# A change to a kernel

A Trainium2 kernel in raw Bass. Each change is traced through the code before it is run; then its result is given, and at the end why.

## The inputs

From the reference program:

~~~python
D_MODEL = 1024
BATCH = 1
SEQ = 256
DEPTH = 2
EPS = 1e-6
ROPE_THETA = 10000.0
NEG_INF = -1e30
D_FF = 2816
N_BRANCH = 3
MIX_WIDTH = 512
MLA_HEADS = 8
MLA_Q_RANK = 256
MLA_KV_RANK = 128
MLA_NOPE = 64
MLA_ROPE = 32
MLA_V = 64
MLA_QK = MLA_NOPE + MLA_ROPE
ATTN_BLOCK_Q = 128
GDN_HEADS = 4
GDN_DK = 128
GDN_DV = 128
GDN_CONV = 4
GDN_CHUNK = 64
MOBA_HEADS = 8
MOBA_DH = 64
MOBA_BLOCK = 256
MOBA_TOPK = 3
MOBA_QCHUNK = 64
IN_SPLITS = (
    MLA_Q_RANK,
    MLA_KV_RANK,
    MLA_ROPE,
    GDN_HEADS * GDN_DK,
    GDN_HEADS * GDN_DK,
    GDN_HEADS * GDN_DV,
    GDN_HEADS,
    GDN_HEADS,
    GDN_HEADS * GDN_DV,
    3 * MOBA_HEADS * MOBA_DH,
    N_BRANCH * D_MODEL,
)
D_IN = sum(IN_SPLITS)
SC_GROUPS = 8
SC_WIDTH = 512
SC_WIDTH_CONV = 3
CF_GROUPS = 8
CF_WIDTH = 512
CF_WIDTH_CONV = 31
EV_IN = 3 * SC_WIDTH + 2 * CF_WIDTH
EV_OUT_IN = SC_WIDTH + CF_WIDTH
LRU_HEADS = 8
LRU_WIDTH = 512
LRU_BLOCK = LRU_WIDTH // LRU_HEADS
LRU_CONV = 4
LRU_C = 8.0
def setup_inputs(seed=0):
    out = dict(first_inputs(seed))
    for name, value in second_inputs(seed + 1).items():
        if name != "x":
            out[name + "_2"] = value
    return out
def setup_inputs(seed=0):
    import zlib
    import numpy as np
    out = dict(_drawn_inputs(seed))
    spreads = {}
    factors = {'ffa_norm': 2.938,
     'mla_cq_norm': 8.0,
     'mla_ckv_norm': 8.0,
     'mla_q_norm': 8.0,
     'mla_k_norm': 8.0,
     'gdn_out_norm': 4.845,
     'moba_q_norm': 8.0,
     'moba_k_norm': 8.0,
     'ffb_norm': 3.761,
     'ev_cf_conv_b_2': 20.542,
     'ev_cf_ln_g_2': 21.388,
     'ev_cf_ln_b_2': 64.0,
     'od_lru_conv_b_2': 200.0,
     'od_lru_ba_2': 200.0,
     'od_lru_bx_2': 200.0,
     'od_q_norm_g_2': 143.672,
     'od_k_norm_g_2': 154.743,
     'ffn_conv_b_2': 64.0,
     'mix_norm_g_2': 2.86,
     'ffn_norm_g_2': 8.0,
     'od_lru_wa_2': 47.504,
     'od_lru_wx_2': 29.104,
     'od_lru_lam_2': 48.304,
     'od_lru_conv_w_2': 8.0}
    for name, (base, spread) in spreads.items():
        noise = np.random.default_rng([zlib.crc32(name.encode()), seed]).standard_normal(out[name].shape)
        drawn = base * np.exp(spread * noise) if base else spread * noise
        out[name] = jnp.asarray(drawn.astype(out[name].dtype))
    for name, factor in factors.items():
        out[name] = (out[name] * factor).astype(out[name].dtype)
    return out
~~~

## The kernel

This version passes the check below. Parts that the changes do not touch are left out, as marked.

~~~python
from contextlib import ExitStack
import numpy as np
import concourse.bass as bass
from concourse import mybir
F32 = mybir.dt.float32
F32R = mybir.dt.float32r
ACT = mybir.ActivationFunctionType
ALU = mybir.AluOpType
AX = mybir.AxisListType
PART = 128
TOK = 256
TT = TOK // PART
DM = 1024
KC = DM // PART
# ... lines 15 to 19 left out
UC = 1024
RAW = 3
SLOTS = 6
AHEAD = SLOTS - 1
# ... lines 24 to 38 left out
SMALL = QR + KVR + LR + 2 * GH
# ... lines 40 to 48 left out
def plan():
# ... lines 50 to 54 left out
    for l in range(DEPTH):
        run(("ffa", l), 3 * FT)
        run(("small", l), 4)
# ... lines 58 to 78 left out
def order():
# ... lines 80 to 83 left out
    def group(key, count, first=0):
        return [AT[key] + first + i for i in range(count)]
# ... lines 86 to 89 left out
    for l in range(DEPTH):
        ffn(("ffa", l))
        take(("small", l), group(("small", l), 4))
# ... lines 93 to 114 left out
STREAM, POS = order()
# ... lines 116 to 132 left out
CONST, N_CONST = columns(
    [("ident", 128), ("tri", 128), ("id64", 64), ("m0", 64), ("m0t", 64), ("mt", (LEVELS - 2) * 64), ("causal", 128),
     ("cosm", TT * 32), ("sinm", TT * 32), ("cosl", TT * 16), ("sinl", TT * 16), ("rows", TAP_ROWS)])
LATE, N_LATE = columns([("dneg", 9 * 128), ("wa", 512), ("wx", 512)])
def constants():
# ... lines 138 to 142 left out
    put("ident", (i == j).astype(np.float32))
# ... lines 144 to 198 left out
def build(nc, stream, params, consts, late_in, x_in, out):
    with ExitStack() as ctx:
        def sb(name, shape, dt=F32):
            return ctx.enter_context(nc.sbuf_tensor(name, shape, dt))
        def sem(name):
            return ctx.enter_context(nc.semaphore(name))
        raw = sb("raw", [PART, RAW, UC])
        w_hi = sb("w_hi", [PART, SLOTS, UC], F32R)
        w_lo = sb("w_lo", [PART, SLOTS, UC], F32R)
# ... lines 208 to 210 left out
        a_hi, a_lo = a_both[:, :, 0, :], a_both[:, :, 1, :]
# ... lines 212 to 219 left out
        ps = ctx.enter_context(nc.psum_tensor("ps", [PART, 8, 512], F32))
# ... lines 221 to 225 left out
        hi_ready, split_ready, unit_used = sem("hi_ready"), sem("split_ready"), sem("unit_used")
# ... lines 227 to 229 left out
        xg_hi, xg_ready = sem("xg_hi"), sem("xg_ready")
        x_ready, sq_ready, stat_ready, var_ready = sem("x_ready"), sem("sq_ready"), sem("stat_ready"), sem("var_ready")
        x_turned, x_tokens, turned, xg_copied, out_ready = (
            sem("x_turned"), sem("x_tokens"), sem("turned"), sem("xg_copied"), sem("out_ready"))
# ... lines 234 to 248 left out
        PE, DV, AC, PO = pe_ev[0], dve_ev[0], act_ev[0], pool_ev[0]
# ... lines 250 to 277 left out
        def const(name, i=0, n=None):
            lo, hi = CONST[name]
            return con[:, lo + i:(hi if n is None else lo + i + n)]
        ident = const("ident")
        def bank(b, lo=0, hi=512):
            return ps[:, b, lo:hi]
# ... lines 284 to 290 left out
        def turned_at(c, banks):
            return bank(banks[c // 2], (c % 2) * TOK, (c % 2 + 1) * TOK)
# ... lines 293 to 312 left out
        small = reg(12288, TT, SMALL)
# ... lines 314 to 321 left out
        hrow = [slice(0, 64), slice(64, 128)]
# ... lines 323 to 334 left out
        tabs = {"mlaq": (small[:, :, 0:32], small[:, :, 32:64]), "mlak": (small[:, :, 64:96], small[:, :, 96:128])}
        mtabs = {"mobaq": (small[:, :, 0:64], small[:, :, 64:128]), "mobak": (small[:, :, 128:192], small[:, :, 192:256])}
        kr, krA, krB = small[:, :, 384:416], small[:, :, 128:160], small[:, :, 160:192]
# ... lines 338 to 385 left out
        block = ctx.enter_context(nc.Block())
        @block.sync
        def _(sp):
# ... lines 389 to 394 left out
            def load(u):
                sp.wait_ge(split_ready, u - RAW + 1)
# ... lines 397 to 403 left out
            def load_ffn(n0):
# ... lines 405 to 408 left out
                with sp.Fori(0, FT - 4) as r:
                    for i, shift in enumerate((1, 1, -2)):
                        u = n0 + 4 + i
                        sp.wait_ge(split_ready, 3 * r + u - RAW + 1)
# ... lines 413 to 436 left out
        @block.scalar
        def _(act):
# ... lines 439 to 442 left out
                act.wait_ge(act_chain, chain[0])
            def split(u, j=0):
                if u >= UNITS:
                    return
                act.wait_ge(raw_loaded[u % RAW], 16 * (u // RAW + 1 + 2 * j))
                if u >= SLOTS:
                    act.wait_ge(unit_used, u - SLOTS + 1 + 6 * j)
                nc.scalar.activation(w_hi[:, u % SLOTS, :], raw[:, u % RAW, :], ACT.Copy).then_inc(hi_ready, 1)
            def token_squares(t, scratch):
                act.wait_ge(x_ready, 4 * t)
                for j in range(TT):
                    nc.scalar.activation(flat(scratch[:, 4 * j:4 * j + 4, :]), x[:, j, :], ACT.Square, accum_out=sc[:, j:j + 1]).then_inc(sq_ready, 1)
            def mix_norm(l, t):
                for c in range(KC):
                    act.wait_ge(turned, 8 * (t - 1) + pair_of(c))
                    nc.scalar.activation(a_hi[:, 12 + c, :], turned_at(c, MIX_TURN), ACT.Copy, scale=whole(("mix", l), c)).then_inc(xg_hi, 1)
                token_squares(t, gates)
                for i in range(-1, 1):
                    split(POS["small", l] + i + AHEAD)
                for c in range(KC):
                    act.wait_ge(xg_ready, 8 * l + pair_of(c))
# ... lines 464 to 469 stand in the diff
                if t == 0:
                    act.dma_start(raw[:, 0, :], stream[0]).then_inc(raw_loaded[0], 16)
                    for i in range(2, KC // 2):
                        act.dma_start(x_feat[:, 2 * i:2 * i + 2, :], x_in[:, 2 * i:2 * i + 2, :]).then_inc(x_loaded[i], 16)
                    act.wait_ge(consts_set, 1)
                    nc.scalar.activation(sc[:, 0:1], ones[:, 0:1], ACT.Copy)
                    split(0)
                    act.wait_ge(gain_loaded, 16)
                    for c in range(KC):
                        act.wait_ge(x_loaded[c // 2], 16)
                        nc.scalar.activation(a_hi[:, c, :], x_feat[:, c, :], ACT.Copy, scale=whole(gain, c)).then_inc(h_hi_ready, 1)
                    split(1)
                    split(2)
                    for c in range(KC):
                        nc.scalar.activation(tmp[:, c, :], x_feat[:, c, :], ACT.Square).then_inc(sq_ready, 1)
                    for u in range(3, AHEAD):
                        split(u)
                    return
                for c in range(KC):
                    act.wait_ge(turned, 8 * (t - 1) + pair_of(c))
                    nc.scalar.activation(a_hi[:, c, :], turned_at(c, TURN), ACT.Copy, scale=whole(gain, c)).then_inc(h_hi_ready, 1)
# ... lines 491 to 500 left out
            def low_half(p, u_end, j=0):
                act.wait_ge(unit_used, u_end + 6 * j)
                nc.scalar.activation(glo, ps[:, 4 + 2 * p:6 + 2 * p, TOK:512], ACT.Copy).then_inc(lo_copied, 1)
            def gu_high(F, p, used, j=0):
                act.wait_ge(gu_ready, F + 1 + 2 * j)
                if used:
                    act.wait_ge(unit_used, used + 6 * j)
# ... lines 508 to 554 left out
            def gate_tile(l, i):
                act.wait_ge(unit_used, gate_at(l, i) + 1)
                nc.scalar.activation(gates[:, i, :], bank(6 + i % 2, 0, TOK), ACT.Tanh, scale=0.5).then_inc(gate_evac, 1)
            def exp_scores(g, scale, rs=None):
                p = g % 2
                by = (lambda e, tt: scale) if rs is None else (lambda e, tt: rs[:, 8 * tt + 2 * (g % 4) + e:8 * tt + 2 * (g % 4) + e + 1])
# ... lines 561 to 573 left out
                nc.scalar.activation(a_hi[:, chunk, :], bank(4 + g % 2, 0, TOK), ACT.Copy).then_inc(o_hi, 1)
            def attention(l, kind, chunk, scale, rs=None):
                n0 = 8 * l + 4 * kind
                for j in range(4):
                    for f in FILLS[kind][j][0]:
                        if f[0] == "g" and f[1] == 9:
                            continue
                        split(fill_at(l, f) + AHEAD)
                        if f[0] == "g":
                            gate_tile(l, f[1])
                    evac_pt(n0 + j)
                    f, = FILLS[kind][j][1]
                    split(fill_at(l, f) + AHEAD)
                    if j < 3:
                        exp_scores(n0 + j + 1, scale, rs)
                    if f[0] == "g":
                        gate_tile(l, f[1])
                    o_high(n0 + j, chunk + j)
                f = LAST_FILL[kind]
                split(fill_at(l, f) + AHEAD)
                if f[0] == "g":
# ... lines 595 to 602 stand in the diff
                    i = nc.scalar.activation(small[:, j, :], bank(j, 0, SMALL), ACT.Copy, scale=sc[:, 4 + j:5 + j])
                i.then_inc(*AC.sig(l, "sm"))
                act.wait_ge(*AC.at(l, "sm"))
                nc.scalar.activation(sc[:, 40:48].rearrange("p (a b) -> p a b", b=4), small[:, :, 416:420], ACT.Tanh, scale=0.5)
                act.wait_ge(*DV.at(l, "z0"))
                link(nc.scalar.activation(sc[:, 48:56], sc[:, 32:40], ACT.Abs))
                nc.scalar.activation(sc[:, 56:60], whole(("alog", l), 0, 4), ACT.Exp)
                nc.scalar.activation(sc[:, 64:72], sc[:, 48:56], ACT.Exp, scale=-1.0).then_inc(*AC.sig(l, "spe"))
                nc.scalar.activation(csq, small[:, :, 0:384], ACT.Square).then_inc(*AC.sig(l, "csq"))
                for i in range(4):
                    split(POS["moba_q", l] + i + AHEAD)
                act.wait_ge(unit_used, POS["moba_q", l] + 4)
                for j in range(TT):
                    i = nc.scalar.activation(mqkv[:, j, :], bank(4 + j), ACT.Copy, scale=sc[:, 4 + j:5 + j])
                i.then_inc(m_ready, 1)
                def th(p):
                    act.wait_ge(conv_ready, 6 * l + p + 1)
                    nc.scalar.activation(yth[:, 2 * p:2 * p + 2, :], y[:, 2 * p:2 * p + 2, :], ACT.Tanh).then_inc(silu_th, 1)
                for p in range(6):
                    u = POS["gdn", l] + 2 * p
                    split(u + AHEAD); split(u + 1 + AHEAD)
                    act.wait_ge(unit_used, u + 2)
# ... lines 625 to 632 left out
                    if p == 1:
                        act.wait_ge(*PO.at(l, "crs"))
                        for j in range(TT):
                            nc.scalar.activation(cn[:, j, 0:QR], small[:, j, 0:QR], ACT.Copy, scale=sc[:, 228 + j:229 + j])
                            i = nc.scalar.activation(cn[:, j, QR:384], small[:, j, QR:384], ACT.Copy, scale=sc[:, 230 + j:231 + j])
# ... lines 638 to 643 left out
                def moba_copy(g):
                    act.wait_ge(unit_used, POS["moba", l] + 4 * g)
# ... lines 646 to 672 left out
                def z_tile(q):
                    act.wait_ge(unit_used, POS["z", l] + 2 * q + 2)
# ... lines 675 to 724 left out
                act.wait_ge(unit_used, u + 1)
                nc.scalar.activation(ksq, ps[:, 0:2, :], ACT.Square).then_inc(*AC.sig(l, "ksq"))
                split(u + 1 + AHEAD)
                act.wait_ge(unit_used, u + 2)
# ... lines 729 to 731 left out
                act.wait_ge(unit_used, u + 3)
# ... lines 733 to 736 left out
                turned = (("qT0", qTl[:, 0:4, :], 4, None), ("qT1", qTl[:, 4:8, :], 2, None),
# ... lines 738 to 742 left out
                for name, o, b, gain in turned:
# ... lines 744 to 752 left out
                    if gain is None:
# ... lines 754 to 827 left out
            def odd():
# ... lines 829 to 842 left out
                def dil_evac(i):
                    g, n = DIL_ORDER[i], 4 if i < 4 else 2
                    act.wait_ge(unit_used, d0 + 4 * i + n)
# ... lines 846 to 953 left out
        @block.gpsimd
        def _(pool):
# ... lines 956 to 995 left out
            for j in range(TAP_STEP):
                r, m = slice(TAP_ROWS * j, TAP_ROWS * (j + 1)), len(range(j, CFK, TAP_STEP))
# ... lines 998 to 1001 left out
            for c in range(4):
                part = slice(n_taps // 4 * c, n_taps // 4 * (c + 1))
# ... lines 1004 to 1014 left out
        @block.vector
        def _(dve):
# ... lines 1017 to 1027 left out
            def split(u, j=0):
                if u >= UNITS:
                    return
                dve.wait_ge(hi_ready, u + 1 + 6 * j)
                V.tensor_tensor(w_lo[:, u % SLOTS, :], raw[:, u % RAW, :], w_hi[:, u % SLOTS, :], ALU.subtract
                                ).then_inc(split_ready, 1)
            def update(t, units, factor, gain=None):
                for i in range(4):
                    if i < 3:
                        dve.wait_ge(bank_done, 3 * (t - 1) + i + 1)
                    else:
                        dve.wait_ge(unit_used, units)
                    V.scalar_tensor_tensor(x_quarter(i), bank(i), factor, x_quarter(i), ALU.mult, ALU.add).then_inc(x_ready, 1)
# ... lines 1041 to 1043 left out
            def store(t, units):
                for c in range(KC):
                    if c < KC - 2:
                        dve.wait_ge(bank_done, 3 * (t - 1) + c // 2 + 1)
                    else:
                        dve.wait_ge(unit_used, units)
# ... lines 1050 to 1066 left out
            def diagonals(t):
                dve.wait_ge(rs_ready, t + 1)
                V.tensor_scalar(diag[:, 0:128], ident, sc[:, 4:5], None, ALU.mult)
                V.tensor_scalar(diag[:, 128:256], ident, sc[:, 5:6], None, ALU.mult).then_inc(diag_ready, 1)
            def gained_low(t, c, gain):
# ... lines 1072 to 1075 left out
                V.scalar_tensor_tensor(a_lo[:, c, :], turned_at(c, TURN) if t else x_feat[:, c, :], whole(gain, c), a_hi[:, c, :],
                                       ALU.mult, ALU.subtract).then_inc(h_ready, 1)
            def scaled_narrow(p, u_end):
                dve.wait_ge(unit_used, u_end)
# ... lines 1080 to 1085 left out
            def mixer_low(l, t, c):
                dve.wait_ge(xg_hi, 8 * l + pair_of(c))
                V.scalar_tensor_tensor(a_lo[:, 12 + c, :], turned_at(c, MIX_TURN), whole(("mix", l), c), a_hi[:, 12 + c, :], ALU.mult, ALU.subtract
                                       ).then_inc(xg_ready, 1)
            def mix_norm(l, t):
                for c in range(KC):
                    mixer_low(l, t, c)
                for i in range(-2, 1):
                    split(POS["small", l] + i + AHEAD)
                variance(t)
                scales(t)
                def low(c):
                    dve.wait_ge(h_hi_ready, 8 * t + c + 4)
                    V.tensor_tensor(a_lo[:, c:c + 4, :], tmp[:, c:c + 4, :], a_hi[:, c:c + 4, :], ALU.subtract).then_inc(h_ready, 4)
                for c in range(KC):
                    dve.wait_ge(xg_copied, 8 * l + c + 1)
                    V.tensor_tensor(tmp[:, c, :], tmp[:, c, :], bank(7, 0, TOK), ALU.mult).then_inc(hn_ready, 1)
                    if c == 3:
                        split(POS["small", l] + 1 + AHEAD)
                    if c == 5:
                        low(0)
                split(POS["small", l] + 2 + AHEAD)
# ... lines 1108 to 1119 left out
            def gu_low(F, p, j=0):
                dve.wait_ge(gu_hi_ready, F + 1 + 2 * j)
                V.tensor_tensor(a_lo[:, 8 + p, :], gu2[:, p, :], a_hi[:, 8 + p, :], ALU.subtract).then_inc(gu_split, 1)
# ... lines 1123 to 1177 left out
            def rotate(v, heads, half_, tabs, m1, m2):
# ... lines 1179 to 1189 left out
                def sums(n, done=None):
# ... lines 1191 to 1193 left out
                    if done is None:
# ... lines 1195 to 1198 left out
            def score_max(g, scale, rs=None):
# ... lines 1200 to 1205 left out
                if rs is None:
# ... lines 1207 to 1219 left out
            def o_low(g, chunk):
                dve.wait_ge(o_hi, g + 1)
                V.tensor_tensor(a_lo[:, chunk, :], bank(4 + g % 2, 0, TOK), a_hi[:, chunk, :], ALU.subtract
                                ).then_inc(o_split, 1)
            def merge(l, i):
                n, dp = (1, 2, 0)[i // 4], i % 4
                dve.wait_ge(unit_used, POS["branch_gdn", l] + i + 1)
# ... lines 1227 to 1237 left out
            def attention(l, kind, chunk, scale, rs=None):
# ... lines 1239 to 1241 left out
                for j in range(4):
                    first, (second,) = FILLS[kind][j]
                    if j < 3:
                        normalise(n0 + j)
                    if j or kind:
                        for f in first:
# ... lines 1248 to 1252 left out
                    if kind == 0 and j == 0:
                        dve.wait_ge(*AC.at(l, "oz_hi"))
                        V.tensor_tensor(a_lo[:, 12:16, :], reg(8192, 4, TOK), a_hi[:, 12:16, :], ALU.subtract
# ... lines 1256 to 1301 left out
            def mixer(l):
                split(POS["small", l] + 3 + AHEAD)
                link(V.memset(cb[:, :, 0:3], 0.0))
                dve.wait_ge(*AC.at(l, "sm"))
                for j in range(TT):
                    i = V.tensor_tensor(sc[:, 32 + 4 * j:36 + 4 * j], small[:, j, 420:424], whole(("dtb", l), 0, 4), ALU.add)
# ... lines 1308 to 1378 left out
                for f in range(3):
                    i = V.scalar_tensor_tensor(a_lo[:, 8 + f, :], bank(6 + f // 2, (f % 2) * TOK, (f % 2 + 1) * TOK),
# ... lines 1381 to 1563 left out
                for dp in range(4):
# ... lines 1565 to 1567 left out
                    V.tensor_tensor(a_lo[:, 2 * dp:2 * dp + 2, :], msum[:, dp, :].rearrange("p (a b) -> p a b", b=TOK), a_hi[:, 2 * dp:2 * dp + 2, :],
# ... lines 1569 to 1597 left out
            def even(t):
# ... lines 1599 to 1604 left out
                for i in range(4):
                    dve.wait_ge(unit_used, n0 + 2 * i + 2)
# ... lines 1607 to 1614 left out
                def short_in(i):
                    dve.wait_ge(unit_used, n0 + 10 + 2 * i)
# ... lines 1617 to 1636 left out
                def short_out(q):
                    dve.wait_ge(unit_used, b0 + 2 + 2 * q)
# ... lines 1639 to 1641 left out
                def short_low(q):
                    dve.wait_ge(*AC2.at(0, f"ysc_hi{q}"))
                    V.tensor_tensor(a_lo[:, 8 + 2 * q:10 + 2 * q, :], o2[:, 2 * q:2 * q + 2, :], a_hi[:, 8 + 2 * q:10 + 2 * q, :],
# ... lines 1645 to 1669 left out
                tick(V.tensor_scalar(diag[:, 0:128], ident, sc[:, 276:277], None, ALU.mult))
                V.tensor_scalar(diag[:, 128:256], ident, sc[:, 277:278], None, ALU.mult).then_inc(*DV2.sig(0, "lndiag"))
# ... lines 1672 to 1693 left out
                for p in range(2):
                    dve.wait_ge(*AC2.at(0, f"o2_hi{p}"))
                    V.tensor_tensor(a_lo[:, 12 + 2 * p:14 + 2 * p, :], o2[:, 4 + 2 * p:6 + 2 * p, :], a_hi[:, 12 + 2 * p:14 + 2 * p, :],
# ... lines 1697 to 1699 left out
            def odd(t):
# ... lines 1701 to 1707 left out
                for q in range(4):
                    dve.wait_ge(unit_used, n0 + 2 * q + 2)
# ... lines 1710 to 1713 left out
                    if q < 2:
                        dve.wait_ge(lru_copy, q + 1)
                        for k in range(LK):
                            for i in (2 * q, 2 * q + 1):
                                w = whole("lruconv", LK * i + k)
                                if k == 0:
                                    n[i] = tick(V.tensor_scalar(xc[:, i, :], lx[:, i, 0:TOK], w, whole("lrubias", i), ALU.mult, ALU.add))
                                    continue
# ... lines 1722 to 1797 left out
                def part(j):
                    dve.wait_ge(unit_used, POS["od_out"] + j + 1)
# ... lines 1800 to 1818 left out
                V.tensor_tensor(a_lo[:, 8:12, :], thi, a_hi[:, 8:12, :], ALU.subtract).then_inc(*DV2.sig(0, "ylru_lo"))
# ... lines 1820 to 1838 left out
            def d_low(pair):
                dve.wait_ge(d_hi, pair + 1)
                V.tensor_tensor(a_lo[:, 12 + pair, :], bank(6, TOK * pair, TOK * (pair + 1)), a_hi[:, 12 + pair, :], ALU.subtract).then_inc(d_lo, 1)
# ... lines 1842 to 1871 left out
                    update(t, POS["ffn", i] + 3 * FT, 1.0, ("mix2", 1))
                else:
                    store(t, POS["ffn", i] + 3 * FT)
        @block.tensor
        def _(pe):
            def mm(o, a, b, start=True, stop=True, **k):
                return nc.tensor.matmul(o, a, b, start=start, stop=stop, **k)
            def first_stat():
                pe.wait_ge(consts_set, 1)
                pe.wait_ge(consts_loaded, 16)
                pe.wait_ge(sq_sum, 1)
                for q in range(2):
                    for j in range(TT):
                        i = mm(bank(5, j, j + 1), ssum[:, q, 128 * j:128 * j + 128], ones[:, 0:1], start=(q == 0 and j == 0),
                               stop=(q == 1), skip_group_check=True)
                i.then_inc(stat_ready, 1)
            def first_turn():
                pe.wait_ge(consts_loaded, 16)
                for i in range(4):
                    n, j = i // TT, i % TT
                    for c in range(4):
# ... lines 1893 to 1905 stand in the diff
            def mix_spread(l, t):
                pe.wait_ge(xg_copied, 8 * l + 8)
                pe.wait_ge(diag_ready, t + 1)
                mm(bank(7, 0, TOK), ones[:], diag[:]).then_inc(bc_ready, 1)
            def fm(u, o, j=0, t=None, middle=None, ks=range(KC)):
                s = u % SLOTS
                pe.wait_ge(split_ready, u + 1 + 6 * j)
                for k in ks:
                    if t is not None:
                        pe.wait_ge(h_ready, 8 * t + k + 1)
                    if middle and k == KC // 2:
                        middle()
                    w = slice(k * 128, (k + 1) * 128)
                    mm(o, w_hi[:, s, w], a_hi[:, k, :], start=(k == 0), stop=False)
                    mm(o, w_hi[:, s, w], a_lo[:, k, :], start=False, stop=False)
# ... lines 1921 to 1926 stand in the diff
                    pe.wait_ge(split_ready, u + q + 1 + 6 * j)
                    for k in range(KC):
                        w = slice(k * 128, (k + 1) * 128)
                        mm(bank(b + q), w_hi[:, s, w], flat(a_both[:, k, :, :]), start=(k == 0), stop=False)
                for q in range(2):
                    s = (u + q) % SLOTS
                    for k in range(KC):
                        w = slice(k * 128, (k + 1) * 128)
                        i = mm(bank(b + q, 0, TOK), w_lo[:, s, w], a_hi[:, k, :], start=False, stop=(k == KC - 1))
                    i.then_inc(unit_used, 1)
            def fm_pair(u, b, t):
                s = [(u + q) % SLOTS for q in range(2)]
                o = [bank(b, q * TOK, (q + 1) * TOK) for q in range(2)]
                for k in range(KC):
                    w = slice(k * 128, (k + 1) * 128)
                    pe.wait_ge(h_hi_ready, 8 * t + k + 1)
                    for q in range(2):
                        if k == 0:
                            pe.wait_ge(split_ready, u + q + 1)
                        mm(o[q], w_hi[:, s[q], w], a_hi[:, k, :], start=(k == 0 and q == 0), stop=False, skip_group_check=True)
                        mm(o[q], w_lo[:, s[q], w], a_hi[:, k, :], start=False, stop=False, skip_group_check=True)
                for k in range(KC):
                    w = slice(k * 128, (k + 1) * 128)
                    pe.wait_ge(h_ready, 8 * t + k + 1)
                    for q in range(2):
                        i = mm(o[q], w_hi[:, s[q], w], a_lo[:, k, :], start=False, stop=(k == KC - 1), skip_group_check=True)
                        if k == KC - 1:
                            i.then_inc(unit_used, 1)
            def km(u, chunk, first, last, j=0):
                s = u % SLOTS
                pe.wait_ge(split_ready, u + 1 + 6 * j)
                for n in range(KC):
                    o = bank(n // 2, (n % 2) * TOK, (n % 2 + 1) * TOK)
                    w = slice(n * 128, (n + 1) * 128)
                    mm(o, w_hi[:, s, w], a_hi[:, chunk, :], start=(first and n % 2 == 0), stop=False, skip_group_check=True)
                    mm(o, w_hi[:, s, w], a_lo[:, chunk, :], start=False, stop=False, skip_group_check=True)
                    i = mm(o, w_lo[:, s, w], a_hi[:, chunk, :], start=False, stop=last, skip_group_check=True)
                    if last and n % 2 and n < KC - 1:
                        i.then_inc(bank_done, 1)
                i.then_inc(unit_used, 1)
            def km_tokens(u, chunk, first, last, j=0):
                s = u % SLOTS
                pe.wait_ge(split_ready, u + 1 + 6 * j)
                for n in range(2):
                    w = slice(512 * n, 512 * n + 512)
                    for tt in range(TT):
                        o, tk = bank(TT * n + tt), slice(128 * tt, 128 * tt + 128)
                        mm(o, a_hi[:, chunk, tk], w_hi[:, s, w], start=first, stop=False)
                        mm(o, a_hi[:, chunk, tk], w_lo[:, s, w], start=False, stop=False)
                        i = mm(o, a_lo[:, chunk, tk], w_hi[:, s, w], start=False, stop=last)
                        if last and (n, tt) != (1, TT - 1):
                            i.then_inc(bank_done, 1)
                i.then_inc(unit_used, 1)
            def tm(u, b, cols, kts, k0, first, last, t=None, c0=0, raw_of=None, middle=None):
                s = u % SLOTS
                pe.wait_ge(split_ready, u + 1)
                step = UC // kts
                for i in range(kts):
# ... lines 1985 to 1995 stand in the diff
                        st, sp_ = first and i == 0, last and i == kts - 1
                        mm(o, a_hi[:, c0 + k, tk], w_hi[:, s, w], start=st, stop=False)
                        mm(o, a_hi[:, c0 + k, tk], w_lo[:, s, w], start=False, stop=False)
                        q = mm(o, a_lo[:, c0 + k, tk], w_hi[:, s, w], start=False, stop=sp_)
                q.then_inc(unit_used, 1)
            def ffn(n0, F0, t):
                def gate_up(f, u, j=0):
                    pe.wait_ge(gs_ready, F0 + f - 1 + 2 * j)
                    p = f % 2
                    if f < FT - 1:
                        fm_wide(u, 4 + 2 * p, j)
                    else:
                        fm(u, bank(4 + 2 * p, 0, TOK))
                        fm(u + 1, bank(4 + 2 * p, TOK, 512))
                def down(f, u, first, last, j=0):
                    pe.wait_ge(gu_split, F0 + f + 1 + 2 * j)
                    (km if t == NORMS - 1 else km_tokens)(u, 8 + f % 2, first, last, j)
                if t:
                    turn_x(t, TURN)
                    fm_pair(n0, 4, t)
                else:
                    pe.wait_ge(consts_set, 1)
# ... lines 2018 to 2024 stand in the diff
                gate_up(2, n0 + 4)
                if t == 0:
                    pe.wait_ge(x_tokens, 4)
                if t == NORMS - 1:
                    pe.wait_ge(xg_copied, 8 * DEPTH + 4)
                down(0, n0 + 6, True, False)
                gate_up(3, n0 + 7)
                with pe.Fori(0, (FT - 6) // 2) as j:
                    down(1, n0 + 9, False, False, j)
                    gate_up(4, n0 + 10, j)
                    down(2, n0 + 12, False, False, j)
                    gate_up(5, n0 + 13, j)
                down(FT - 5, n0 + 3 * FT - 9, False, False)
                gate_up(FT - 2, n0 + 3 * FT - 8)
                gate_up(FT - 1, n0 + 3 * FT - 6)
                down(FT - 4, n0 + 3 * FT - 4, False, False)
                down(FT - 3, n0 + 3 * FT - 3, False, False)
                down(FT - 2, n0 + 3 * FT - 2, False, False)
                down(FT - 1, n0 + 3 * FT - 1, False, True)
            def gate_unit(l, i, ks=range(KC)):
                if i >= 2:
                    pe.wait_ge(gate_evac, 24 * l + i - 1)
                else:
                    pe.wait_ge(zs_ready, 2 * l + i + 1)
                fm(gate_at(l, i), bank(6 + i % 2, 0, TOK), ks=ks)
            def branch_unit(l, i):
# ... lines 2051 to 2055 left out
                s = u % SLOTS
                pe.wait_ge(split_ready, u + 1)
                for d in range(2):
                    o = bank(6 + i % 2, d * TOK, (d + 1) * TOK)
                    for k in range(4):
                        w, c = slice(k * 256 + d * 128, k * 256 + d * 128 + 128), 8 + 4 * n + k
                        mm(o, w_hi[:, s, w], a_hi[:, c, :], start=(k == 0), stop=False)
                        mm(o, w_hi[:, s, w], a_lo[:, c, :], start=False, stop=False)
                        q = mm(o, w_lo[:, s, w], a_hi[:, c, :], start=False, stop=(k == 3))
                q.then_inc(unit_used, 1)
# ... lines 2066 to 2070 left out
            def attention(l, kind, q, k, v, lead):
# ... lines 2072 to 2081 left out
                def turn(j):
                    g = n0 + j
                    pe.wait_ge(p_ready, g + 1)
                    for e in range(2):
                        for b in range(3):
                            i = nc.tensor.transpose(bank(2 + e, 128 * b, 128 * b + 128), Pb[g % 2][:, e, 128 * b:128 * b + 128], ident)
# ... lines 2088 to 2100 left out
                    i.then_inc(o_ready, 1)
                scores(0)
                for step in lead:
                    step()
                for j in range(4):
                    for f in FILLS[kind][j][0]:
                        fill(l, f)
                    if j < 3:
                        if kind and j == 1:
                            pe.wait_ge(*AC.at(l, "kT1"))
                        scores(j + 1)
                    turn(j)
                    for f in FILLS[kind][j][1]:
                        fill(l, f)
                    pv(j)
                fill(l, LAST_FILL[kind])
            def mixer(l, t):
                ev = lambda s, st: pe.wait_ge(*s.at(l, st))
                turn_x(t, MIX_TURN)
                for i in range(4):
                    tm(POS["small", l] + i, 0, SMALL, 2, 2 * i, i == 0, i == 3, c0=12, raw_of=l)
# ... lines 2122 to 2128 stand in the diff
                        nc.tensor.transpose(ps[0:LD, 6, 128:256], diag[:, 0:LD], ident).then_inc(*PE.sig(l, "cums"))
                    p = i // 2
                    if i == 4:
                        pe.wait_ge(m_ready, 3 * l + 1)
                    fm(POS["gdn", l] + i, bank((2 + p) % 6, (i % 2) * TOK, (i % 2 + 1) * TOK), 0, t if i == 0 else None)
                ev(AC, "cn")
                ev(DV, "cumcp")
                for f in range(3):
                    for tt in range(2):
                        q = nc.tensor.transpose(bank(6 + f // 2, (f % 2) * TOK + 128 * tt, (f % 2) * TOK + 128 * tt + 128),
                                                cn[:, tt, 128 * f:128 * f + 128], ident)
                q.then_inc(*PE.sig(l, "cT"))
                def z_unit(i, ks=range(KC)):
                    fm(POS["z", l] + i, bank(6 + i // 2, (i % 2) * TOK, (i % 2 + 1) * TOK), ks=ks)
                front, rear = range(KC // 2), range(KC // 2, KC)
                def cover(m, ks):
                    if m < 3:
                        z_unit(1 + m, ks)
                    else:
                        gate_unit(l, m - 3, ks)
                def moba(g, i, middle=None):
                    tm(POS["moba", l] + 4 * (g - 1) + i, 4, 512, 2, 2 * i, i == 0, i == 3, middle=middle)
# ... lines 2151 to 2181 left out
                blocks(2, lambda o, tt, h: nc.tensor.transpose(o, A[:, 4 * tt + h, :], ident), "AT")
                ev(DV, "gvar")
                blocks(0, lambda o, tt, h: nc.tensor.transpose(o, vT(tt, h), ident), "vtok")
                ev(DV, "Et")
                blocks(6, lambda o, tt, h: nc.tensor.transpose(o, kT(tt, h), ident), "ktok")
# ... lines 2187 to 2193 left out
                blocks(4, lambda o, tt, h: nc.tensor.transpose(o, QK[:, 4 * tt + h, :], ident), "QKT")
# ... lines 2195 to 2197 left out
                def small(bk, f, step, blocks=halves):
# ... lines 2199 to 2201 left out
                for m in range(1, LEVELS - 1):
# ... lines 2203 to 2205 left out
                    small(0, lambda o, r, b: mm(o, ATMh[m % 2][r, b, :], X[r, b, :]), ("U", m))
# ... lines 2207 to 2210 left out
                    small(2, lambda o, r, b: mm(o, XTh[r, b, :], U[r, b, :]), ("X", m),
# ... lines 2212 to 2214 left out
                    small(4, lambda o, r, b: mm(o, U[r, b, :], XTh[r, b, :]), ("T", m))
# ... lines 2216 to 2241 left out
                def moba_turn(qk, step):
                    for c in range(4):
                        for tt in range(2):
                            i = nc.tensor.transpose(bank(2 * qk + c // 2, (c % 2) * TOK + 128 * tt, (c % 2) * TOK + 128 * tt + 128),
                                                    mqkv[:, 2 * qk + tt, 128 * c:128 * c + 128], ident)
# ... lines 2247 to 2257 left out
                def state_turn():
                    ev(DV, "on")
                    for h in range(4):
                        for tt in range(2):
                            i = nc.tensor.transpose(bank(4 + h // 2, (h % 2) * TOK + 128 * tt, (h % 2) * TOK + 128 * tt + 128),
                                                    O[:, 4 * tt + h, :], ident)
                    i.then_inc(*PE.sig(l, "oT"))
                ev(AC, "mobaT")
                hp = lambda n: slice(64 * (n % 2), 64 * (n % 2) + 64)
# ... lines 2267 to 2273 left out
                s = u % SLOTS
                pe.wait_ge(split_ready, u + 1)
                for n in range(2):
                    for j in range(TT):
                        tk = slice(128 * j, 128 * j + 128)
                        o, w = bank(2 * n + j), slice(512 * n, 512 * n + 512)
                        mm(o, a_hi[:, 10, tk], w_hi[:, s, w], start=True, stop=False)
                        mm(o, a_hi[:, 10, tk], w_lo[:, s, w], start=False, stop=False)
                        i = mm(o, a_lo[:, 10, tk], w_hi[:, s, w], start=False, stop=True)
                i.then_inc(unit_used, 1)
                pe.wait_ge(o_split, 8 * l + 4)
                tm(u + 1, 4, 512, 2, 0, True, True, c0=8)
                pe.wait_ge(gate_evac, 24 * l + EARLY_GATES)
                s = (u + 2) % SLOTS
                pe.wait_ge(split_ready, u + 3)
                for j in range(TT):
                    tk = slice(128 * j, 128 * j + 128)
                    for k in range(2):
                        o, w = bank(7, TOK * j, TOK * j + TOK), slice(512 * k, 512 * k + 256)
                        mm(o, a_hi[:, 8 + k, tk], w_hi[:, s, w], start=(k == 0), stop=False)
                        mm(o, a_hi[:, 8 + k, tk], w_lo[:, s, w], start=False, stop=False)
                        i = mm(o, a_lo[:, 8 + k, tk], w_hi[:, s, w], start=False, stop=(k == 1))
                i.then_inc(unit_used, 1)
                def turned(name, m, b, h0):
                    for h in range(h0, h0 + 4):
                        for tt in range(2):
                            c = (h % 2) * TOK + 128 * tt
                            i = nc.tensor.transpose(ps[0:LD, b + (h - h0) // 2, c:c + 128], m[:, 8 * tt + h, :], ident)
# ... lines 2302 to 2306 left out
                turned("qT0", ql, 4, 0)
                ev(AC, "vcopy")
                turned("qT1", ql, 2, 4)
                ev(DV, "mlak")
                turned("kT0", kl, 0, 0)
                gate_unit(l, EARLY_GATES + 2)
                ev(AC, "kT0")
                attention(l, 1, lambda n: qTl[:, n, :], lambda n: kTl[:, n, :], lambda tt, n: vl[:, tt, 64 * n:64 * n + 64],
                          (lambda: gate_unit(l, EARLY_GATES + 3), lambda: turned("kT1", kl, 4, 4)))
# ... lines 2316 to 2321 left out
            def even(t):
                n0 = POS["ev_in"]
                def pair_unit(i):
# ... lines 2325 to 2331 left out
                    for q in range(2):
                        fm(n0 + 2 * i + q, bank(b, q * TOK, (q + 1) * TOK), middle=(lambda: ffn_spread(t)) if i == 1 and q else None)
                def conv(p):
                    pe.wait_ge(u_spread[p], 16 * TAP_STEP)
                    pe.wait_ge(pair_read, 4)
                    for i in (2 * p, 2 * p + 1):
                        for g in range(TAP_GROUPS):
                            for q in range(TAP_STEP):
                                b, r = TAP_STEP * i + q, slice(TAP_ROWS * q, TAP_ROWS * (q + 1))
# ... lines 2341 to 2344 left out
                def b_unit(i):
                    pe.wait_ge(pair_read, 6)
                    fm(n0 + 16 + i, bank(6 + i // 2, (i % 2) * TOK, (i % 2 + 1) * TOK))
# ... lines 2348 to 2380 left out
            def odd(t):
# ... lines 2382 to 2384 left out
                for i in range(2, 8):
                    fm(n0 + i, bank(OD_BANK[i // 2], (i % 2) * TOK, (i % 2 + 1) * TOK),
                       middle=(lambda: ffn_spread(t)) if i == 3 else None)
                d0 = POS["dil_in"]
                def dil_units(i, first=0, count=4):
                    b = DIL_BANK[i]
                    for n in range(first, first + count):
# ... lines 2392 to 2403 left out
                nc.tensor.transpose(bank(1, 0, 128), diag[:, 0:128], ident).then_inc(*PE2.sig(0, "dgT"))
# ... lines 2405 to 2413 left out
                def turned(qk, step):
                    for c in range(6):
                        for tt in range(2):
                            o = (c % 2) * TOK + 128 * tt
                            e = nc.tensor.transpose(bank(3 * qk + c // 2, o, o + 128),
                                                    qkv[:, tt, DW * qk + 128 * c:DW * qk + 128 * c + 128], ident)
# ... lines 2420 to 2423 left out
                turned(1, "kT")
                pe.wait_ge(dil_copy, 3)
                turned(0, "qT")
# ... lines 2427 to 2438 left out
                def turn(h):
                    pe.wait_ge(d_p, h + 1)
                    for g in range(DG):
                        for b in range(3):
                            e = nc.tensor.transpose(bank(3 * (h % 2) + g, 128 * b, 128 * b + 128),
                                                    Pd[h % 2][:, g, 128 * b:128 * b + 128], ident)
# ... lines 2445 to 2458 left out
                def part(j):
# ... lines 2460 to 2462 left out
                    s = u % SLOTS
                    pe.wait_ge(split_ready, u + 1)
                    for tt in range(TT):
                        o, tk = bank(7, tt * TOK, (tt + 1) * TOK), slice(128 * tt, 128 * tt + 128)
                        for k in range(4):
                            w = slice(k * 256, k * 256 + 256)
                            mm(o, a_hi[:, 8 + k, tk], w_hi[:, s, w], start=(k == 0), stop=False)
                            mm(o, a_hi[:, 8 + k, tk], w_lo[:, s, w], start=False, stop=False)
                            e = mm(o, a_lo[:, 8 + k, tk], w_hi[:, s, w], start=False, stop=(k == 3))
                    e.then_inc(unit_used, 1)
# ... lines 2473 to 2502 left out
def kernel(**inputs):
# ... lines 2504 to 2507 left out
    def fm(u, w):
        n = w.shape[1] // 128
        stream[u:u + n] = w.reshape(8, 128, n, 128).transpose(2, 1, 0, 3).reshape(n, 128, UC)
    def tm(u, w, kts=2):
        n, c = w.shape[0] // (128 * kts), w.shape[1]
        stream[u:u + n].reshape(n, 128, kts, UC // kts)[:, :, :, :c] = w.reshape(n, kts, 128, c).transpose(0, 2, 1, 3)
# ... lines 2514 to 2522 left out
    for l in range(DEPTH):
# ... lines 2524 to 2528 left out
        tm(AT["small", l], np.concatenate([cq, ckv, kr, gb, ga], 1))
        fm(AT["gdn", l], np.concatenate([gq, gk, gv], 1))
        fm(AT["z", l], gz)
        for i in range(3):
            tm(AT["moba", l] + 4 * i, m[:, 512 * i:512 * i + 512])
        for i in range(3):
            fm(AT["gates_" + "abc"[i], l], gl[:, 1024 * i:1024 * i + 1024])
# ... lines 2536 to 2544 left out
    fm(AT["ev_in"], np.stack([cfa, cfg], 2).reshape(DM, 1024))
    fm(AT["ev_in"] + 8, np.stack([scc, scx], 2).reshape(DM, 1024))
    fm(AT["ev_in"] + 16, scb.reshape(DM, 512))
    km(AT["ev_out"], a["ev_w_out_2"][0])
    od = a["od_w_in_2"][0]
    fm(AT["lru_in"], od[:, :1024])
# ... lines 2551 to 2599 left out
~~~

## The check

Each version is built for the chip and then run in the instruction-level simulator with its race detector on. The run must end, and the outputs must be finite and agree with the reference within bounds. A version can fail by a data race, a semaphore race, a deadlock, NaN or inf, wrong values, a read of memory that it has not written, or a refusal by the build. The simulator fills memory that was never written with NaN and refuses most reads of bytes that still belong to an earlier tile.

## Change 1, to the kernel above

~~~diff
--- before.py
+++ after.py
@@ -464,6 +464,8 @@
                     nc.scalar.activation(tmp[:, c, :], turned_at(c, MIX_TURN), ACT.Copy, scale=whole(("mix", l), c)).then_inc(xg_copied, 1)
                 split(POS["small", l] + 1 + AHEAD)
                 for c in range(KC):
+                    if c == KC - 2:
+                        split(POS["small", l] + 2 + AHEAD)
                     act.wait_ge(hn_ready, 8 * before(t) + c + 1)
                     nc.scalar.activation(a_hi[:, c, :], tmp[:, c, :], ACT.Copy).then_inc(h_hi_ready, 1)
             def ffn_norm(t, gain):
@@ -595,8 +597,7 @@
                     gate_tile(l, f[1])
             def mixer(l):
                 a = sc[:, 32:40].rearrange("p (a b) -> p a b", b=4)
-                for i in range(2, 4):
-                    split(POS["small", l] + i + AHEAD)
+                split(POS["small", l] + 3 + AHEAD)
                 act.wait_ge(unit_used, POS["small", l] + 4)
                 act.wait_ge(rs_ready, 3 * l + 2)
                 for j in range(TT):
@@ -1893,13 +1894,19 @@
                         e = nc.tensor.transpose(bank(i, 128 * c, 128 * c + 128), x_feat[:, 4 * n + c, 128 * j:128 * j + 128], ident)
                     e.then_inc(x_turned, 1)
             def turn_x(t, banks):
-                for n in range(2):
-                    pe.wait_ge(x_ready, 4 * (t - 1) + 2 * n + 2)
-                    for c in range(4 * n, 4 * n + 4):
-                        for j in range(TT):
-                            o = turned_at(c, banks)[:, 128 * j:128 * j + 128]
-                            e = nc.tensor.transpose(o, x[:, j, 128 * c:128 * c + 128], ident)
-                        e.then_inc(turned, 1)
+                def block(c, j):
+                    o = turned_at(c, banks)[:, 128 * j:128 * j + 128]
+                    return nc.tensor.transpose(o, x[:, j, 128 * c:128 * c + 128], ident)
+                pe.wait_ge(x_ready, 4 * (t - 1) + 2)
+                for c in range(4):
+                    block(c, 0)
+                    block(c, 1).then_inc(turned, 1)
+                pe.wait_ge(x_ready, 4 * (t - 1) + 3)
+                for c in range(4, KC):
+                    block(c, 0)
+                pe.wait_ge(x_ready, 4 * (t - 1) + 4)
+                for c in range(4, KC):
+                    block(c, 1).then_inc(turned, 1)
             def ffn_spread(t):
                 pe.wait_ge(diag_ready, t + 1)
                 mm(bank(5, 0, TOK), ones[:], diag[:]).then_inc(bc_ready, 1)
@@ -1921,6 +1928,18 @@
                     i = mm(o, w_lo[:, s, w], a_hi[:, k, :], start=False, stop=(k == KC - 1))
                 if KC - 1 in ks:
                     i.then_inc(unit_used, 1)
+            def fm_late(u, o):
+                s = u % SLOTS
+                pe.wait_ge(hi_ready, u + 1)
+                for k in range(KC):
+                    w = slice(k * 128, (k + 1) * 128)
+                    mm(o, w_hi[:, s, w], a_hi[:, k, :], start=(k == 0), stop=False)
+                    mm(o, w_hi[:, s, w], a_lo[:, k, :], start=False, stop=False)
+                pe.wait_ge(split_ready, u + 1)
+                for k in range(KC):
+                    w = slice(k * 128, (k + 1) * 128)
+                    i = mm(o, w_lo[:, s, w], a_hi[:, k, :], start=False, stop=(k == KC - 1))
+                i.then_inc(unit_used, 1)
             def fm_wide(u, b, j=0):
                 for q in range(2):
                     s = (u + q) % SLOTS
@@ -1985,11 +2004,20 @@
                     k = k0 + i
                     if t is not None:
                         pe.wait_ge(h_ready, 8 * t + k + 1)
-                    if raw_of is not None:
-                        pe.wait_ge(xg_ready, 8 * raw_of + k + 1)
                     if middle and i:
                         middle()
                     w = slice(i * step, i * step + cols)
+                    if raw_of is not None:
+                        pe.wait_ge(xg_hi, 8 * raw_of + k + 1)
+                        for j in range(TT):
+                            tk = slice(128 * j, 128 * j + 128)
+                            mm(bank(b + j, 0, cols), a_hi[:, c0 + k, tk], w_hi[:, s, w], start=(first and i == 0), stop=False)
+                            mm(bank(b + j, 0, cols), a_hi[:, c0 + k, tk], w_lo[:, s, w], start=False, stop=False)
+                        pe.wait_ge(xg_ready, 8 * raw_of + k + 1)
+                        for j in range(TT):
+                            tk = slice(128 * j, 128 * j + 128)
+                            q = mm(bank(b + j, 0, cols), a_lo[:, c0 + k, tk], w_hi[:, s, w], start=False, stop=(last and i == kts - 1))
+                        continue
                     for j in range(TT):
                         o = bank(b + j, 0, cols)
                         tk = slice(128 * j, 128 * j + 128)
@@ -2018,7 +2046,7 @@
                     for _ in range(WARM):
                         mm(bank(7, 0, 128), ones[:], ones[:])
                     fm(n0, bank(4, 0, TOK), 0, t)
-                    fm(n0 + 1, bank(4, TOK, 512))
+                    fm_late(n0 + 1, bank(4, TOK, 512))
                     first_turn()
                 fm(n0 + 2, bank(6, 0, TOK), middle=None if t else first_stat)
                 fm(n0 + 3, bank(6, TOK, 512), middle=lambda: ffn_spread(t))
@@ -2122,7 +2150,7 @@
                 for i in range(4):
                     tm(POS["moba_q", l] + i, 4, 512, 2, 2 * i, i == 0, i == 3, c0=12, middle=None if i else lambda: mix_spread(l, t))
                 for i in range(12):
-                    if i == 4:
+                    if i == 6:
                         ev(DV, "g")
                         mm(bank(6, 0, 8), const("tri"), sc[:, 240:248])
                         mm(bank(6, 8, 12), ones[:], sc[:, 240:244])
~~~

### Trace

1. Hunks in order.
 - ACT `mix_norm`: `split(small+7)` moves ahead of the `hn_ready` wait at c=6. It touches raw, w_hi, `unit_used` and `hi_ready`.
 - ACT `mixer`: only `split(small+8)` remains at its head.
 - PE `turn_x`: the second half waits x_ready +3 for the j=0 blocks, then +4 for the j=1 blocks. It touches x, the PSUM banks of `TURN`/`MIX_TURN`, and `turned`.
 - PE `fm_late`: new; waits `hi_ready` first and `split_ready` before the w_lo matmuls.
 - PE `tm` with `raw_of`: waits `xg_hi`, runs the a_hi matmuls, then waits `xg_ready` for a_lo, on banks 0 and 1.
 - PE `ffn` at t=0: `fm_late(n0 + 1, bank(4, TOK, 512))`.
 - PE `mixer`: the tri/ones matmuls into bank 6 move from i=4 to i=6.

2. Moved split. Let S = POS["small", l]; u = S+7. `act.wait_ge(unit_used, u - SLOTS + 1)` is unit_used >= S+2, so small units 0 and 1 must be consumed. Can that deadlock? Those units need xg_ready up to 8l+4, which DVE's `mixer_low` loop raises before any hn work, and S, S+1 are split well before. The raw load needs split_ready >= S+5, i.e. unit S+4 split, which DVE does in `for i in range(-2, 1)` (S+3, S+4, S+5). ACT's order of splits stays S+4, S+5, S+6, S+7, S+8, so `hi_ready` still counts units in order. Slot (S+7)%6 is that of S+1, free at unit_used S+2. Closed.

3. `fm_late`. At t=0, n0+1 waits `hi_ready` n0+2. That increment rides on the ACT activation that writes w_hi, so the slot is readable. w_lo is read only after `split_ready` n0+2. The a_hi and a_lo chunks were already awaited by the preceding `fm(n0, ..., 0, t)`, whose t=0 is not None. The group opens with start at k=0 on columns 256:512 of bank 4, after the first group of that bank is complete, so clearing the bits there harms no open group. Closed.

4. `tm` with `raw_of`. For k=0, xg_hi >= 8l+1 means ACT wrote a_hi[12]; `a_lo` waits xg_ready 8l+1. With kts=2 and units 0..3, k runs 0..7, and the last q is the a_lo matmul with stop, which carries `unit_used`. Start occurs on the first a_hi matmul of each of banks 0 and 1 only. Writing begins earlier than before, but banks 0 and 1 were read by updates 0 and 1, and `turn_x` has already waited for those. Closed.

5. `turn_x`, the x side. `update` makes quarter i from `bank(i)`, and `km_tokens` puts feature half n and token tile tt in bank TT*n+tt. Quarter 2 is therefore n=1, tt=0, and quarter 3 is n=1, tt=1. `x_quarter` is left out, but `first_turn` uses the same n = i//TT, j = i%TT. block(4..7, 0) reads x made by quarter 2: x_ready 4(t-1)+3 covers it. The x operand is ordered. `turned` still rises c by c, each after its j=1 block, and PE finishes in order.

6. `turn_x`, the PSUM side. Which bank does block(c, 0) write while quarter 3 is pending? `MIX_TURN` is defined in a left-out line, but the printed code pins its set. `tm(POS["small", l] + i, 0, SMALL, ...)` writes banks 0 and 1 after the first xg wait, while ACT has still to read every turned chunk for `tmp` (the `xg_copied` loop). No wait holds PE for those reads, so 0 and 1 are not in it. `tm(POS["moba_q", l] + i, 4, 512, ...)` writes banks 4 and 5 at i=0, k=0, before `middle` runs `mix_spread` and its `pe.wait_ge(xg_copied, 8 * l + 8)`. The split of moba_q's first unit, S+4, is requested by ACT before the `xg_copied` loop, so it does not order this either: 4 and 5 are out. Eight chunks, two per bank, need four banks: {2, 3, 6, 7}.

7. Which half uses bank 3? In the old code the first half wrote at x_ready +2, when updates 2 and 3 could still be reading banks 2 and 3, so c=0..3 must lie in 6 and 7. The second half, c=4..7, lies in 2 and 3, and it waited for +4, which covers both reads. That wait protected the banks as well as x.

8. Run for t at the first mixer norm. DVE: update 2 reads bank 2 and signals x_ready 4(t-1)+3. It then waits `unit_used` and issues update 3, `V.scalar_tensor_tensor(x_quarter(3), bank(3), factor, ...)`, which signals +4 on completion. PE: passes the +3 wait and issues block(4,0), block(5,0), block(6,0), block(7,0). Two of these write bank 3, at columns 0:128 and 256:384, all 128 partitions. The only wait covering update 3, `pe.wait_ge(x_ready, 4 * (t - 1) + 4)`, comes after them.

9. Is there another order between update 3's read and these writes? PE's own writes of bank 3 by `km_tokens` come earlier in its queue. DVE's read is behind `unit_used`, and nothing returns from it to PE before +4. The bank could be in either position of `MIX_TURN[2:]`; both chunk pairs are written at +3, so bank 3 is hit regardless. The Trainium skill's PSUM page also says a TensorE write and a VectorE read on one bank and quadrant at once raise a collision, even on disjoint columns. Here the bytes overlap outright: update 3 reads all 512 columns. The access is unordered on every schedule.

10. Same for `TURN`. `fm_pair(n0, 4, t)` and the bank 5 and 6 uses suggest it lies mostly in 0..3, but its order is left out; the mixer case already suffices.

11. The move of `ev(DV, "g")` to i=6. Bank 6 is not a target of the gdn units ((2+p)%6 covers 0..5), and "cums" is still raised within the same block. The m_ready wait at i=4 stands separately. Whether DVE asks for "cums" before freeing something units 4 and 5 need is in left-out lines. Those units' banks, 4 and 5, are guarded by m_ready as before. Nothing printed shows a cycle.

12. Weighing. Splits, `fm_late`, `tm` and the moved matmuls close on their waits. The early j=0 transposes into bank 3 are unordered with DVE's update 3, which still has to read the down-projection there. A transposed block may even replace sums before they are added to x, but the unordered access itself is met first. The forecast is a data race in PSUM at the first `turn_x(t, MIX_TURN)`, or earlier if a `TURN` use comes first.

Verdict before the run: it fails with a data race (chance of passing: 5 in 100).

### Result

The version failed with a data race.

~~~text
PsumBankConflict: PSUM bank conflict (core 0): PE WRITE(ps) and the earlier DVE READ(ps) both use PSUM bank 3, partitions 0-31, and nothing orders them: the earlier instruction is DVE instruction #196 and engine PE is only synchronized with DVE instructions through #195.
Prior Instruction I-3617 : DVE TensorScalarPtr wait:S[unit_used]>=66 out=[dt.float32@x_set+1536:[[2048, 128], [1, 512]]] in=[dt.float32@ps_set+1536:[[4096, 128], [1, 512]], 1, dt.float32@x_set+1536:[[2048, 128], [1, 512]]] op0=AluOpType.mult reverse0=False op1=AluOpType.add reverse1=False apply_transpose=False is_tensor_scalar_addr=False is_scalar_tensor_tensor=True is_tensor_tensor_scan=False negate_second_output=False  update:S[x_ready]++1
Current Instruction I-6909 :  PE Matmult out=[dt.float32@ps_set+1536:[[4096, 128], [1, 128]]] in=[dt.float32@con_set:[[1120, 128], [1, 128]], dt.float32@x_set+768:[[2048, 128], [1, 128]]] start_tensor_calc=True stop_tensor_calc=True is_transpose=True tile_size=(128, 128) tile_position=(0, 0) 
~~~

## Trying a fix

Steps 6 to 9 found it: PE I-6909 reads `x_set+768`, so it is `block(6, 0)`, writing bank 3, which DVE I-3617, update 3, reads from `ps_set+1536` after `unit_used` 66. The +3 wait covers only bank 2's read. Blocks outside bank 2 must wait for +4.

~~~diff
--- before.py
+++ after.py
@@ -1904,7 +1904,10 @@
                 pe.wait_ge(x_ready, 4 * (t - 1) + 3)
                 for c in range(4, KC):
-                    block(c, 0)
+                    if banks[c // 2] == 2:
+                        block(c, 0)
                 pe.wait_ge(x_ready, 4 * (t - 1) + 4)
                 for c in range(4, KC):
+                    if banks[c // 2] != 2:
+                        block(c, 0)
                     block(c, 1).then_inc(turned, 1)
             def ffn_spread(t):
~~~

Early blocks now write only bank 2, whose read by update 2 raises x_ready to the awaited +3; they also read only the x that this update made. Everything in bank 3 follows +4. Selecting by bank number needs no guess at the order in `TURN` or `MIX_TURN`, and `turned` still rises in chunk order. The remaining risk is a fault that the race hid, chiefly the later "cums" signal, whose DVE consumers are left out. A pass is likely. Chance of passing: 87 in 100.

The patched version passed the check.

The first run shows that chunk 6, in bank 3, may not start at +3, and the pass bears out that the j=0 blocks in bank 2 may; it was not run on a chip. The patch cures the fault and, in the mixer norm, gives up the early start of chunks 6 and 7. Which blocks stay early under `TURN` rests on a left-out line. "Blocks outside bank 2 must wait for +4" is too wide: chunks 0 to 3 still go at +2, as before. No printed line shows another place to mend, and no run tested the other hunks alone.

## Why change 1 failed

The deciding rule comes from the check's message and the Trainium skill's page "PSUM — Partial Sum Buffer": a TensorE write and a VectorE read of one bank and quadrant must be ordered. Before the change, `turn_x` waited for `4 * (t - 1) + 4` ahead of chunks 4 to 7. The page measures an error and wrong data on trn2 when the two overlap, so a chip is exposed to harm (not run).

The trace in hindsight. The forecast of the trace was right, and steps 6 to 9 decided it. One detail in step 11 is false: gdn units 4 and 5 have p = 2, so both write bank 4, and bank 5 belongs to units 6 and 7; the `m_ready` wait at i=4 precedes all four, so nothing turned on it. Step 6 took moba_q's first unit as S+4 and derived the banks of the left-out `MIX_TURN`. The message confirms bank 3 for chunk 6, which puts it last in `MIX_TURN`, at t=1, the first mixer norm. Step 10's guess about `TURN` and step 11's doubt about "cums" rested on left-out lines. The patched version keeps the moved `ev(DV, "g")`, the splits, `fm_late` and `tm`, and it passes, so in the simulator none of them fails.

To carry over. When a wait is split so that part of the work starts earlier, check the destination as well as the source: here the old count also promised that the pending reader had left the PSUM bank about to be written.
